# A change to a kernel

A Trainium2 kernel in Tile. Each change is traced through the code before it is run; then its result is given, and at the end why.

## The inputs

From the reference program:

~~~python
D_MODEL = 1024
BATCH = 1
SEQ = 512
DEPTH = 2
CTX_LEN = 256
GRID_W = 64
HEAD_DIM = 64
A_HEADS = 8
A_KV_HEADS = 2
A_GROUP = A_HEADS // A_KV_HEADS
A_WINDOW = 128
A_BLOCK = 128
B_HEADS = 4
NA_ROWS = 8
NA_COLS = 16
NA_QCOLS = 16
C_HEADS = 4
C_Q_RANK = 256
C_KV_RANK = 128
C_NOPE = 64
C_ROPE = 32
C_V = 64
C_BLOCK = 128
MIX_WIDTH = A_HEADS * HEAD_DIM + B_HEADS * HEAD_DIM + C_HEADS * C_V
IN_WIDTHS = (A_HEADS * HEAD_DIM, A_KV_HEADS * HEAD_DIM, A_KV_HEADS * HEAD_DIM,
             B_HEADS * HEAD_DIM, B_HEADS * HEAD_DIM, B_HEADS * HEAD_DIM,
             C_Q_RANK, C_KV_RANK, C_ROPE)
IN_WIDTH = (A_HEADS + 2 * A_KV_HEADS + 3 * B_HEADS) * HEAD_DIM + C_Q_RANK + C_KV_RANK + C_ROPE
D_FF = 4 * D_MODEL
N_MOD = 6
ROPE_BASE = 10000.0
EPS = 1e-6
NEG_INF = -1e30
kernel_name = 'hybrid_dit_parallel_head_groups'
_drawn_inputs = setup_inputs
def setup_inputs(seed: int = 0) -> dict:
    key = jax.random.key(seed)
    ks = jax.random.split(key, 19)
    def nrm(k, shape, s):
        return jax.random.normal(k, shape, jnp.float32) * s
    def gain(k, shape):
        return 1.0 + 0.1 * jax.random.normal(k, shape, jnp.float32)
    return {
        'x': nrm(ks[0], (BATCH, SEQ, D_MODEL), 1.0),
        'c': nrm(ks[1], (BATCH, D_MODEL), 1.0),
        'ctx': nrm(ks[2], (BATCH, CTX_LEN, D_MODEL), 1.0),
        'c_ctx': nrm(ks[3], (D_MODEL,), 1.0),
        'w_ada': nrm(ks[4], (DEPTH, D_MODEL, N_MOD * D_MODEL), 0.5 * D_MODEL ** -0.5),
        'b_ada': nrm(ks[5], (DEPTH, N_MOD * D_MODEL), 0.02),
        'norm1_g': gain(ks[6], (DEPTH, D_MODEL)),
        'norm2_g': gain(ks[7], (DEPTH, D_MODEL)),
        'w_in': nrm(ks[8], (DEPTH, D_MODEL, IN_WIDTH), D_MODEL ** -0.5),
        'attn_sink': nrm(ks[9], (DEPTH, A_HEADS), 0.5),
        'na_rpb': nrm(ks[10], (DEPTH, B_HEADS, 2 * NA_ROWS - 1, 2 * NA_COLS - 1), 0.2),
        'mla_q_norm_g': gain(ks[11], (DEPTH, C_Q_RANK)),
        'mla_w_uq': nrm(ks[12], (DEPTH, C_Q_RANK, C_HEADS * (C_NOPE + C_ROPE)), C_Q_RANK ** -0.5),
        'mla_kv_norm_g': gain(ks[13], (DEPTH, C_KV_RANK)),
        'mla_w_ukv': nrm(ks[14], (DEPTH, C_KV_RANK, C_HEADS * (C_NOPE + C_V)), C_KV_RANK ** -0.5),
        'w_out': nrm(ks[15], (DEPTH, MIX_WIDTH, D_MODEL), MIX_WIDTH ** -0.5),
        'w_mlp_in': nrm(ks[16], (DEPTH, D_MODEL, D_FF), D_MODEL ** -0.5),
        'w_mlp_out': nrm(ks[17], (DEPTH, D_FF, D_MODEL), D_FF ** -0.5),
        'final_norm_g': gain(ks[18], (D_MODEL,)),
    }
def setup_inputs(seed=0):
    import zlib
    import numpy as np
    out = dict(_drawn_inputs(seed))
    spreads = {}
    factors = {'norm1_g': 6.081,
     'attn_sink': 8.0,
     'na_rpb': 8.0,
     'mla_q_norm_g': 8.0,
     'mla_w_uq': 2.701,
     'mla_kv_norm_g': 8.0}
    for name, (base, spread) in spreads.items():
        noise = np.random.default_rng([zlib.crc32(name.encode()), seed]).standard_normal(out[name].shape)
        drawn = base * np.exp(spread * noise) if base else spread * noise
        out[name] = __import__('jax').numpy.asarray(drawn.astype(out[name].dtype))
    for name, factor in factors.items():
        out[name] = (out[name] * factor).astype(out[name].dtype)
    return out
~~~

## The kernel

This version passes the check below. Parts that the changes do not touch are left out, as marked.

~~~python
import numpy as np
from contextlib import ExitStack
import concourse.bass as bass
import concourse.tile as tile
from concourse import mybir
from concourse._compat import with_exitstack
F32 = mybir.dt.float32
F32R = mybir.dt.float32r
AF = mybir.ActivationFunctionType
ALU = mybir.AluOpType
AX = mybir.AxisListType
PSUM = bass.MemoryType.PSUM
DRAM = bass.MemoryType.DRAM
P = 128
D = 1024
SEQ = 512
CTX = 256
DEPTH = 2
GRID_W = 64
D_FF = 4096
KC = D // P
# ... lines 22 to 28 stand in the diff
    x_in, ctx_in, cT, w_ada, brow, g1T, g2T, w_in, sinkb, rpbx, qgT, kvgT,
    w_uq, w_ukv, w_out, w_mlp_in, w_mlp_out, fgain,
    ident_in, ropeA, ropeC, maskA_in, maskB_in, out,
):
    nc = tc.nc
    V, A, G, T = nc.vector, nc.scalar, nc.gpsimd, nc.tensor
    cp = ctx.enter_context(tc.tile_pool(name="cp", bufs=1))
    sb = ctx.enter_context(tc.tile_pool(name="sb", bufs=1))
    pp = ctx.enter_context(tc.tile_pool(name="pp", bufs=1, space=PSUM))
    dp = ctx.enter_context(tc.tile_pool(name="dp", bufs=1, space=DRAM))
    def bc(ap):
# ... lines 40 to 59 stand in the diff
        return t_
    ct = const([KC, 32], cT, "ct")
    ident = const([P], ident_in, "ident")
    xt = []
    for t in range(6):
        t_ = cp.tile([P, D], F32, name=f"x{t}")
        src = x_in[t * P:(t + 1) * P, :] if t < 4 else ctx_in[(t - 4) * P:(t - 3) * P, :]
        nc.sync.dma_start(t_, src)
        xt.append(t_)
    g1 = const([DEPTH, KC], g1T.rearrange("l p k -> p l k"), "g1")
    g2 = const([DEPTH, KC], g2T.rearrange("l p k -> p l k"), "g2")
    qg = const([DEPTH, 2], qgT.rearrange("l p k -> p l k"), "qg")
    kvg = const([DEPTH, 1], kvgT.rearrange("l p k -> p l k"), "kvg")
    sink = const([DEPTH, 8], sinkb.rearrange("l p h -> p l h"), "sink")
    nsink = cp.tile([P, DEPTH, 8], F32, name="nsink")
# ... lines 75 to 141 stand in the diff
        V.tensor_scalar(r, ss, 1.0 / n, EPS, ALU.mult, ALU.add)
        G.tensor_tensor(r, r, mhalf[:, 0:ss.shape[1]], ALU.pow)
        return r
    def norm_xn(tiles):
        ss = small(2 * len(tiles), "ss", 4)
        xn = []
        for i, t in enumerate(tiles):
            pr = (page(512, name="xn"), page(512, name="xn"))
            for h in range(2):
                A.activation(pr[h], xt[t][:, h * 512:(h + 1) * 512], AF.Square,
                             accum_out=ss[:, 2 * i + h:2 * i + h + 1])
# ... lines 153 to 161 left out
    def norm_T(groups, l, which):
        xns = [norm_xn(g) for g in groups]
        cols = mod_cols(l, which)
        ntok = P * sum(len(g) for g in groups)
        hh, hl = [], []
        for k in range(KC):
            hi = page(ntok, F32R, "hh")
            lo = page(ntok, F32R, "hl")
            off = 0
            for g, xn in zip(groups, xns):
                n = P * len(g)
                pt = ps_t()
# ... lines 174 to 180 stand in the diff
                        a_, s_ = cols(k, w)
                        V.tensor_scalar(tf[:, c0:c1], pt[:, c0:c1], a_, s_, ALU.mult, ALU.add)
                A.copy(hi[:, off:off + n], tf)
                G.tensor_tensor(lo[:, off:off + n], tf, bc(hi[:, off:off + n]), ALU.subtract)
                off += n
            hh.append(hi)
            hl.append(lo)
        return hh, hl
    def load_split(src, shape):
        raw = raw_tile(shape)
        for dst_sl, s_ in src:
            nc.sync.dma_start(raw[dst_sl], s_)
        hi = w_tile(shape, "wh")
        lo = w_tile(shape, "wl")
        A.copy(hi, raw)
        V.tensor_tensor(lo, raw, bc(hi), ALU.subtract)
        return hi, lo
    ALLP = slice(None)
    def w3(l, c0, n, k0, nk):
        return w_in[l, k0 * P:(k0 + nk) * P, c0:c0 + n].rearrange("(k p) c -> p k c", p=P)
    def feat_chunk(l, h, c0, ntok):
        hh, hl = h
        wh, wl = load_split([(ALLP, w3(l, c0, P, 0, KC))], [KC, P])
        segs = [(0, 512)] if ntok == 512 else [(0, 384), (384, 384)]
        res = []
        for s0, n in segs:
            ps = ps_d()
            for k in range(KC):
                T.matmul(ps[:, :n], wh[:, k, :], hh[k][:, s0:s0 + n], start=(k == 0), stop=False)
                T.matmul(ps[:, :n], wh[:, k, :], hl[k][:, s0:s0 + n], start=False, stop=False)
                T.matmul(ps[:, :n], wl[:, k, :], hh[k][:, s0:s0 + n], start=False, stop=(k == KC - 1))
            res.append((ps, s0, n))
        return res
# ... lines 214 to 227 stand in the diff
                continue
            nx = min(512, s0 + n) - s0
            r0, nr = s0 // GRID_W, nx // GRID_W
            dst = t_[:, 0:512].rearrange("p (b r c) -> p r b c", b=4, r=8)[:, r0:r0 + nr]
            A.activation(dst, ps[:, :nx].rearrange("p (r b c) -> p r b c", b=4, c=16), AF.Copy, scale=scale)
            if nx < n:
                A.activation(t_[:, s0 + nx:s0 + n], ps[:, nx:n], AF.Copy, scale=scale)
        return t_
    H0, H1 = slice(0, 64), slice(64, 128)
    def stack_q(t_, n):
        outs = []
        for own, oth in ((H0, H1), (H1, H0)):
            q_ = page(n, F32R, "qs")
            A.copy(q_[own], t_[own])
            V.tensor_tensor(q_[oth], t_[own], bc(q_[own]), ALU.subtract)
            outs.append(q_)
        return outs
    def dup_k(t_, n):
        outs = []
        for own, oth in ((H0, H1), (H1, H0)):
            kh = page(n, F32R, "kh")
            kl = page(n, F32R, "kl")
            A.copy(kh[own], t_[own])
            A.copy(kh[oth], t_[own])
            V.tensor_tensor(kl[own], t_[own], bc(kh[own]), ALU.subtract)
            V.tensor_copy(kl[oth], bc(kl[own]))
            outs.append((kh, kl))
        return outs
    def tok_major(t_):
        v_ = page(768, name="vtok")
        for b0, nb in ((0, 4), (4, 2)):
            pt = ps_t()
            for b in range(nb):
                T.transpose(pt[:, b * P:(b + 1) * P], t_[:, (b0 + b) * P:(b0 + b + 1) * P], ident)
            V.tensor_copy(v_[:, b0 * P:(b0 + nb) * P], pt[:, :nb * P])
        return v_
    evac_flip = [0]
    def evac_copy(dst, src):
        evac_flip[0] ^= 1
        if evac_flip[0]:
            A.copy(dst, src)
        else:
            V.tensor_copy(dst, src)
    def att_unit(rows, vap, put, sinkcols=None):
        m = [small(4, "m0", 6), small(4, "m1", 6)]
        sm = small(4, "sm", 6)
# ... lines 274 to 280 stand in the diff
                ps = ps_s()
                np_ = len(row["passes"])
                for j, (lh, rh) in enumerate(row["passes"]):
                    T.matmul(ps[:, :n], lh, rh[:, c0:c0 + n], start=(j == 0), stop=(j == np_ - 1))
                dst = p_[:, off:off + n]
                acc = m[i % 2][:, r:r + 1]
                if mask is None:
                    V.tensor_scalar(dst, ps[:, :n], 0.0, init, ALU.add, ALU.min, accum_out=acc)
                else:
                    src = ps[:, :n]
                    if len(mask.shape) == 3:
                        nb = mask.shape[1]
                        src = src.rearrange("p (b c) -> p b c", b=nb)
# ... lines 294 to 309 left out
        for r, p_ in enumerate(pts):
# ... lines 311 to 324 left out
        pv = ps_v()
        for i, kb in enumerate(order):
# ... lines 327 to 330 left out
            pt = ps_t()
            for r in range(4):
                if have[r]:
                    T.transpose(pt[:, r * P:(r + 1) * P], pts[r][:, pos[r][kb]:pos[r][kb] + P], ident)
            pT = sb.tile([P, 512], F32, tag="pT", name="pT", bufs=3)
            if qb - qa == 2:
                evac_copy(pT, pt)
            else:
                evac_copy(pT.rearrange("p (h q) -> p h q", h=2)[:, :, qa * P:qb * P],
                          pt.rearrange("p (h q) -> p h q", h=2)[:, :, qa * P:qb * P])
            for hs in range(2):
                T.matmul(pv[64 * hs:64 * hs + 64, qa * P:qb * P], vap(kb, hs),
                         pT[:, (2 * hs + qa) * P:(2 * hs + qb) * P],
                         start=(i == 0), stop=(i == len(order) - 1), tile_position=(0, 64 * hs))
        put(pv)
    def nsink_col(sinkcols, r):
        return sinkcols[1][:, r // 2, r % 2:r % 2 + 1]
    def put_split(src, hi, lo):
        A.copy(hi, src)
        V.tensor_tensor(lo, src, bc(hi), ALU.subtract)
    def w_out_part(l, OT, chunks, tiles, gates):
        for dh in range(2):
            cs = slice(dh * 512, (dh + 1) * 512)
            ws = []
            for i in range(0, len(chunks), 2):
                c = chunks[i]
                if c < 4:
                    src = [((slice(64 * h, 64 * h + 64), ALLP, ALLP),
                            w_out[l, h * 256 + c * 64:h * 256 + c * 64 + 128, cs].rearrange("(j p) n -> p j n", p=64))
                           for h in range(2)]
                else:
                    src = [(ALLP, w_out[l, c * P:(c + 2) * P, cs].rearrange("(j p) n -> p j n", p=P))]
                ws.append(load_split(src, [2, 512]))
            for t in tiles:
                ps = ps_d()
                ts_ = slice(t * P, (t + 1) * P)
                n = len(chunks)
                for i, c in enumerate(chunks):
                    wh, wl = ws[i // 2]
                    oh, ol = OT[c]
                    T.matmul(ps, oh[:, ts_], wh[:, i % 2, :], start=(i == 0), stop=False)
                    T.matmul(ps, oh[:, ts_], wl[:, i % 2, :], start=False, stop=False)
                    T.matmul(ps, ol[:, ts_], wh[:, i % 2, :], start=False, stop=(i == n - 1))
# ... lines 374 to 380 stand in the diff
    rC = cp.tile([96, 2, 512], F32, name="ropeC")
    nc.sync.dma_start(rC, ropeC)
    maskA = const([3, P], maskA_in, "maskA")
# ... lines 384 to 456 stand in the diff
            sc_ = (sink[:, l, :].rearrange("p (g j) -> p g j", g=2)[:, :, 2 * jp:2 * jp + 2],
                   nsink[:, l, :].rearrange("p (g j) -> p g j", g=2)[:, :, 2 * jp:2 * jp + 2])
            for n in range(4 if last else 6):
                rows = []
                for i, hd in enumerate(heads):
                    q_ = QA[hd][:, n * P:(n + 1) * P]
                    kh, kl = KA[i // 2]
                    segs = [(512, 256, None)]
                    if n < 4:
                        b0, b1 = max(n - 1, 0), min(n + 1, 3)
                        m0 = b0 - (n - 1)
                        segs.append((b0 * P, (b1 - b0 + 1) * P, maskA[:, m0:m0 + b1 - b0 + 1, :]))
                    rows.append(dict(passes=[(q_, kh), (q_, kl)], segs=segs))
                def put(pv, n=n, jp=jp):
# ... lines 471 to 478 stand in the diff
            hi = page(768, F32R, "cth")
            lo = page(768, F32R, "ctl")
            gcol = qg[:, l, b:b + 1] if b < 2 else kvg[:, l, 0:1]
            for t0, nt in ((0, 4), (4, 2)):
                if last and b < 2 and t0 == 4:
                    continue
                pt = ps_t()
# ... lines 486 to 492 stand in the diff
            cT_.append((hi, lo))
        R = slice(64, 96)
        krf = page(768, name="krf")
        for t0, nt in ((0, 4), (4, 2)):
            pt = ps_t()
            for i in range(nt):
                T.transpose(pt[0:32, i * P:(i + 1) * P], craw[t0 + i][:, 384:416], ident)
# ... lines 500 to 506 stand in the diff
            lo = page(n, F32R, "upl")
            if perm:
                r_ = raw.rearrange("p (h s c) -> p s h c", h=4, s=2)
                A.copy(hi.rearrange("p (s h c) -> p s h c", h=4, s=2), r_)
                V.tensor_tensor(lo.rearrange("p (s h c) -> p s h c", h=4, s=2), r_,
                                bc(hi).rearrange("p (s h c) -> p s h c", h=4, s=2), ALU.subtract)
                return hi, lo
            A.copy(hi, raw)
            V.tensor_tensor(lo, raw, bc(hi), ALU.subtract)
# ... lines 516 to 520 left out
        for tt in range(6):
            ps = ps_d()
            ts_ = slice(tt * P, (tt + 1) * P)
            o_ = ps[:, :256]
# ... lines 525 to 530 left out
        for p_ in range(2):
            QC, KCp = [], []
            kres = []
            for s0 in (0, 384):
                ps = ps_d()
                sl = slice(s0, s0 + 384)
                l0, l1 = ukv[0][:, p_ * P:(p_ + 1) * P], ukv[1][:, p_ * P:(p_ + 1) * P]
                T.matmul(ps[:, :384], l0, ckh[:, sl], start=True, stop=False)
                T.matmul(ps[:, :384], l1, ckh[:, sl], start=False, stop=False)
# ... lines 540 to 546 stand in the diff
                V.tensor_copy(kh[H0], kf[H0])
                V.tensor_tensor(kl[H0], kf[H0], bc(kh[H0]), ALU.subtract)
                A.copy(kh[R], krf[R])
                V.tensor_tensor(kl[R], krf[R], bc(kh[R]), ALU.subtract)
                KCp.append((kh, kl))
# ... lines 552 to 558 stand in the diff
                    for kc in range(2):
                        cw = slice(kc * 384 + hd * 96, kc * 384 + hd * 96 + 96)
                        T.matmul(ps[S96, :n], uq[0][:, cw], cT_[kc][0][:, sl], start=(kc == 0), stop=False)
                        T.matmul(ps[S96, :n], uq[1][:, cw], cT_[kc][0][:, sl], start=False, stop=False)
                        T.matmul(ps[S96, :n], uq[0][:, cw], cT_[kc][1][:, sl], start=False, stop=(kc == 1))
                    A.activation(qf[S96, sl], ps[S96, :n], AF.Copy, scale=cscale)
                rope(qf, S96, rC, SHUF8)
                qh, ql = page(nq, F32R, "qch"), page(nq, F32R, "qcl")
                A.copy(qh[S96], qf[S96])
# ... lines 568 to 570 left out
            for u in range(2 if last else 3):
                rows = []
                for i in range(2):
                    for n in (2 * u, 2 * u + 1):
                        qs_ = slice(n * P, (n + 1) * P)
                        qh, ql = QC[i]
                        kh, kl = KCp[i]
                        segs = [(512, 256, None)]
                        if n < 4:
                            segs.append((0, 512, None))
                        rows.append(dict(passes=[(qh[S96, qs_], kh[S96]), (ql[S96, qs_], kh[S96]),
                                                 (qh[S96, qs_], kl[S96])], segs=segs))
                def put(pv, u=u, p_=p_):
                    oh, ol = OT[6 + p_]
                    put_split(pv[:, :256], oh[:, u * 256:(u + 1) * 256], ol[:, u * 256:(u + 1) * 256])
# ... lines 586 to 639 stand in the diff
            for c in range(GS):
                f0 = (g * GS + c) * P
                wh, wl = load_split(
                    [(ALLP, w_mlp_in[l, :, f0:f0 + P].rearrange("(k p) f -> p k f", p=P))], [KC, P])
                uh = page(ntok, F32R, "uh")
                ul = page(ntok, F32R, "ul")
                for s0, n in halves:
                    sl = slice(s0, s0 + n)
                    ps = ps_d()
                    for k in range(KC):
# ... lines 650 to 656 stand in the diff
                    V.tensor_tensor(ul[:, sl], r_, bc(uh[:, sl]), ALU.subtract)
                us[g, c] = (uh, ul)
        def mlp2(g):
# ... lines 660 to 668 stand in the diff
                        [(ALLP, w_mlp_out[l, f0:f0 + 2 * P, cs].rearrange("(j p) n -> p j n", p=P))], [2, 512])
                    for cc in range(2):
                        c = c2 + cc
                        uh, ul = us[g, c]
                        for t, a_ in enumerate(acc):
                            ts_ = slice(t * P, (t + 1) * P)
                            T.matmul(a_, uh[:, ts_], wh[:, cc, :], start=(c == 0), stop=False)
                            T.matmul(a_, uh[:, ts_], wl[:, cc, :], start=False, stop=False)
                            T.matmul(a_, ul[:, ts_], wh[:, cc, :], start=False, stop=(c == GS - 1))
                for t, a_ in enumerate(acc):
                    resid(a_, t, dh, gates)
        NG = D_FF // (GS * P)
        mlp1(0)
        for g in range(NG):
# ... lines 683 to 691 stand in the diff
        for h_ in range(2):
            A.activation(o_[h_], xt[t][:, h_ * 512:(h_ + 1) * 512], AF.Square, accum_out=ss[:, h_:h_ + 1])
        s2 = small(1, "ss2", 4)
        V.tensor_tensor(s2, ss[:, 0:1], ss[:, 1:2], ALU.add)
        r = rstat(s2, D)
        for h_ in range(2):
            if t == 0:
                fg_ = page(512, name="fg")
                nc.sync.dma_start(fg_, fgain[0:1, h_ * 512:(h_ + 1) * 512].partition_broadcast(P))
# ... lines 701 to 706 left out
def _consts():
# ... lines 708 to 730 left out
    qi = (np.arange(P) % 16)[:, None]
    kj = (np.arange(P) % 16)[None, :]
    ok = [kj >= qi - 8, kj >= qi + 8, (kj >= qi - 8) & (kj <= qi + 7), kj <= qi - 9, kj <= qi + 7]
    maskB = np.stack([np.where(o, 0.0, BIG).astype(f) for o in ok], axis=1)
    return ident, ropeA, ropeC, maskA, maskB
def _layout(inp):
    f = np.float32
    L = DEPTH
    c, cc = inp["c"], inp["c_ctx"]
# ... lines 740 to 747 stand in the diff
    def colT(g, n):
        return np.ascontiguousarray(g.reshape(L, n, P).transpose(0, 2, 1))
    sinkb = np.ascontiguousarray(np.broadcast_to(inp["attn_sink"][:, None, :], (L, P, 8)))
    q = np.arange(P)
    qr, qi = q // 16, q % 16
    d3, k = np.meshgrid(np.arange(3) - 1, np.arange(P), indexing="ij")
    kr, kj = (k // 16).reshape(-1), (k % 16).reshape(-1)
    dl = d3.reshape(-1)
    dr = kr[None, :] - qr[:, None] + 7
    dc = 16 * dl[None, :] + kj[None, :] - qi[:, None] + 15
    inside = (dc >= 0) & (dc <= 30)
    rp = inp["na_rpb"]
    rpbx = np.where(inside, rp[:, :, dr, np.clip(dc, 0, 30)], f(0.0)).astype(f)
    ident, ropeA, ropeC, maskA, maskB = _consts()
    return dict(
        x=inp["x"][0], ctx=inp["ctx"][0], cT=cT, w_ada=inp["w_ada"], brow=brow,
        g1T=colT(inp["norm1_g"], KC), g2T=colT(inp["norm2_g"], KC), w_in=inp["w_in"], sinkb=sinkb,
        rpbx=np.ascontiguousarray(rpbx), qgT=colT(inp["mla_q_norm_g"], 2), kvgT=colT(inp["mla_kv_norm_g"], 1),
# ... lines 766 to 768 left out
def kernel(**inputs):
# ... lines 770 to 776 left out
    for name, a in arrs.items():
        a = np.ascontiguousarray(a)
        arrays[f"in_{name}_dram"] = a
        args.append(nc.dram_tensor(f"in_{name}_dram", a.shape, _mybir.dt.from_np(a.dtype), kind="ExternalInput").ap())
# ... lines 781 to 786 left out
~~~

## The check

Each version is built for the chip and then run in the instruction-level simulator with its race detector on. The run must end, and the outputs must be finite and agree with the reference within bounds. A version can fail by a data race, a semaphore race, a deadlock, NaN or inf, wrong values, a read of memory that it has not written, or a refusal by the build. The simulator fills memory that was never written with NaN and refuses most reads of bytes that still belong to an earlier tile. Tile gives a tile its slot at its first write; tiles of one tag take their slots in the order in which the code first writes them, while other ready work may be reordered; a deadlock over slots is found when the kernel is built.

## Change 1, to the kernel above

~~~diff
--- before.py
+++ after.py
@@ -22,7 +22,7 @@
 EPS = 1e-6
 BIG = 1e30
 HUGE = 3e38
-NPAGES = 46
+NPAGES = 33
 @with_exitstack
 def hybrid_dit_kernel(
     ctx: ExitStack, tc: tile.TileContext,
@@ -40,20 +40,26 @@
         return ap.bitcast(F32)
     def page(n, dt=F32, name="pgf"):
         return sb.tile([P, n], dt, tag="pg", name=name, bufs=NPAGES)
+    def temp(n, dt=F32, name="tmp"):
+        return sb.tile([P, n], dt, tag="tm", name=name, bufs=4)
+    def prob(n, name="prob"):
+        return sb.tile([P, n], F32, tag="pr", name=name, bufs=8)
     def raw_tile(shape):
         return sb.tile([P] + shape, F32, tag="raw", name="raw", bufs=3)
     def w_tile(shape, name):
-        return sb.tile([P] + shape, F32R, tag="w4", name=name, bufs=6)
+        return sb.tile([P] + shape, F32R, tag="w4", name=name, bufs=5)
     def small(n, tag, bufs):
         return sb.tile([P, n], F32, tag=tag, name=tag, bufs=bufs)
     def ps_d():
         return pp.tile([P, 512], F32, tag="d", name="psd", bufs=2)
     def ps_s():
-        return pp.tile([P, 512], F32, tag="s", name="pss", bufs=3)
+        return pp.tile([P, 512], F32, tag="s", name="pss", bufs=2)
     def ps_t():
         return pp.tile([P, 512], F32, tag="t", name="pst", bufs=2)
     def ps_v():
         return pp.tile([P, 512], F32, tag="v", name="psv", bufs=1)
+    def ps_a():
+        return pp.tile([P, 512], F32, tag="a", name="psa", bufs=1)
     def const(shape, src, name):
         t_ = cp.tile([P] + shape, F32, name=name)
         nc.sync.dma_start(t_, src)
@@ -75,67 +81,74 @@
     V.tensor_scalar(nsink, sink, -1.0, None, ALU.mult)
     mhalf = cp.tile([P, 16], F32, name="mhalf")
     V.memset(mhalf, -0.5)
-    ce = cp.tile([P, KC, 32], F32, name="ce")
-    A.activation(ce, ct, AF.Exp, scale=-1.0)
+    ce = temp(KC * 32, name="ce")
+    cf = ct.rearrange("p k c -> p (k c)")
+    A.activation(ce, cf, AF.Exp, scale=-1.0)
     V.tensor_scalar(ce, ce, 1.0, None, ALU.add)
     V.reciprocal(ce, ce)
-    V.tensor_tensor(ct, ct, ce, ALU.mult)
+    V.tensor_tensor(cf, cf, ce, ALU.mult)
     modT = {}
     gdram = {}
-    def ada(l, rnd):
-        ps = ps_v()
+    def ada_steps(l, m):
+        ps = ps_a()
         for k in range(KC):
-            for h in range(2):
-                raw = raw_tile([1024])
-                c0 = rnd * 2048 + h * 1024
-                nc.sync.dma_start(raw, w_ada[l, k * P:(k + 1) * P, c0:c0 + 1024])
-                for j in range(2):
-                    r0 = 32 * (2 * h + j)
-                    T.matmul(ps[r0:r0 + 32, :], ct[:, k, :], raw[:, j * 512:(j + 1) * 512],
-                             start=(k == 0), stop=(k == KC - 1), tile_position=(0, r0))
-        br = page(512, name="brow")
-        nc.sync.dma_start(br, brow[l, rnd])
-        ar = page(512, name="ar")
-        V.tensor_tensor(ar, ps, br, ALU.add)
-        pt = ps_t()
-        for q in range(4):
+            raw = raw_tile([D])
+            nc.sync.dma_start(raw, w_ada[l, k * P:(k + 1) * P, m * D:(m + 1) * D])
+            for j in range(4):
+                T.matmul(ps[32 * j:32 * j + 32, :256], ct[:, k, :], raw[:, j * 256:(j + 1) * 256],
+                         start=(k == 0), stop=(k == KC - 1), tile_position=(0, 32 * j))
+            yield
+        br = temp(256, name="brow")
+        nc.sync.dma_start(br, brow[l, m])
+        ar = temp(256, name="ar")
+        V.tensor_tensor(ar, ps[:, :256], br, ALU.add)
+        if m in (2, 5):
+            gd = dp.tile([2, D], F32, name=f"gate{l}_{m}")
+            for j in range(4):
+                nc.sync.dma_start(gd[:, j * 256:(j + 1) * 256], ar[32 * j:32 * j + 2, :])
+            gdram[l, m] = gd
+            return
+        pt = ps_a()
+        for q in range(2):
             T.transpose(pt[:, q * P:(q + 1) * P], ar[:, q * P:(q + 1) * P], ident)
-        m = cp.tile([P, 4, 4, 2], F32, name=f"mod{l}_{rnd}")
-        V.tensor_copy(m, pt.rearrange("p (q j w) -> p q j w", q=4, j=4)[:, :, :, 0:2])
-        modT[l, rnd] = m
-        if rnd == 0:
-            return
-        j0 = 0 if rnd == 1 else 2
-        gd = dp.tile([2, D], F32, name=f"gate{l}_{rnd}")
-        for jj in range(2):
-            r0 = 32 * (j0 + jj)
-            nc.sync.dma_start(gd[:, jj * 512:(jj + 1) * 512], ar[r0:r0 + 2, :])
-        gdram[l, rnd] = gd
-    def load_gate(l, rnd, nw):
+        mt = cp.tile([P, 4, 2, 2], F32, name=f"mod{l}_{m}")
+        V.tensor_copy(mt.rearrange("p j q w -> p q j w"),
+                      pt[:, :256].rearrange("p (q j w) -> p q j w", q=2, j=4)[:, :, :, 0:2])
+        modT[l, m] = mt.rearrange("p j q w -> p (j q) w")
+    def ada_all():
+        for l in range(DEPTH):
+            for m in range(6):
+                yield from ada_steps(l, m)
+                ada_done.add((l, m))
+    ada_done = set()
+    ada_it = ada_all()
+    def pump(n):
+        for _ in range(n):
+            if next(ada_it, 0) == 0:
+                return
+    def pump_until(l, m):
+        while (l, m) not in ada_done:
+            if next(ada_it, 0) == 0:
+                return
+    def load_gate(l, m, nw):
+        pump_until(l, m)
         tiles = {}
         for w in range(nw):
             for dh in range(2):
-                g_ = page(512, name="gate")
+                g_ = sb.tile([P, 512], F32, tag="gate", name="gate", bufs=4)
                 nc.sync.dma_start(
-                    g_, gdram[l, rnd][w:w + 1, dh * 512:(dh + 1) * 512].partition_broadcast(P))
+                    g_, gdram[l, m][w:w + 1, dh * 512:(dh + 1) * 512].partition_broadcast(P))
                 tiles[w, dh] = g_
         return tiles
-    amul = {}
     def mod_cols(l, which):
-        if which == 1:
-            sc, scj, sh, shj, g_ = modT[l, 0], 2, modT[l, 0], 0, g1
-        else:
-            sc, scj, sh, shj, g_ = modT[l, 2], 0, modT[l, 1], 2, g2
-        if (l, which) not in amul:
-            a_ = cp.tile([P, 2, 2, 4], F32, name=f"am{l}_{which}")
-            for w in range(2):
-                V.scalar_tensor_tensor(
-                    a_[:, w], sc[:, :, scj:scj + 2, w].rearrange("p q j -> p j q"), 1.0,
-                    g_[:, l, :].rearrange("p (j q) -> p j q", j=2), ALU.add, ALU.mult)
-            amul[l, which] = a_
-        a_ = amul[l, which]
+        m, g_ = (0, g1) if which == 1 else (3, g2)
+        pump_until(l, m + 1)
+        sh, sc = modT[l, m], modT[l, m + 1]
+        a_ = cp.tile([P, 2, KC], F32, name=f"am{l}_{which}")
+        for w in range(2):
+            V.scalar_tensor_tensor(a_[:, w], sc[:, :, w], 1.0, g_[:, l, :], ALU.add, ALU.mult)
         def cols(k, w):
-            return a_[:, w, k // 4, k % 4:k % 4 + 1], sh[:, k % 4, shj + k // 4, w:w + 1]
+            return a_[:, w, k:k + 1], sh[:, k, w:w + 1]
         return cols
     def rstat(ss, n):
         r = small(ss.shape[1], "rst", 4)
@@ -174,7 +187,7 @@
                 for i in range(len(g)):
                     T.transpose(pt[:, i * P:(i + 1) * P],
                                 xn[i][k // 4][:, (k % 4) * P:(k % 4 + 1) * P], ident)
-                tf = page(n, name="tf")
+                tf = temp(n, name="tf")
                 nx = P * sum(1 for t in g if t < 4)
                 for w, (c0, c1) in enumerate(((0, nx), (nx, n))):
                     if c1 > c0:
@@ -214,14 +227,14 @@
     SHUF16 = [i ^ 16 for i in range(32)]
     SHUF8 = [i ^ 8 for i in range(32)]
     def rope(t_, rows, tab, mask):
-        sh = page(512, name="shuf")
+        sh = temp(512, name="shuf")
         V.stream_shuffle(sh[rows], t_[rows, 0:512], mask)
         V.tensor_tensor(sh[rows], sh[rows], tab[rows, 1, :], ALU.mult)
         G.tensor_tensor(t_[rows, 0:512], t_[rows, 0:512], tab[rows, 0, :], ALU.mult)
         V.tensor_tensor(t_[rows, 0:512], t_[rows, 0:512], sh[rows], ALU.add)
     def evac_raw(res, scale, perm):
         n_all = sum(n for _, _, n in res)
-        t_ = page(n_all, name="qkraw")
+        t_ = temp(n_all, name="qkraw")
         for ps, s0, n in res:
             if not perm:
                 A.activation(t_[:, s0:s0 + n], ps[:, :n], AF.Copy, scale=scale)
@@ -274,7 +287,7 @@
         pts = []
         for r, row in enumerate(rows):
             w_ = sum(s[1] for s in row["segs"])
-            p_ = page(w_, name="prob")
+            p_ = prob(w_)
             off = 0
             init = HUGE if sinkcols is None else nsink_col(sinkcols, r)
             for i, (c0, n, mask) in enumerate(row["segs"]):
@@ -374,7 +387,7 @@
                 resid(ps, t, dh, gates)
     def resid(ps, t, dh, gates):
         cs = slice(dh * 512, (dh + 1) * 512)
-        tmp = page(512, name="tmp")
+        tmp = temp(512, name="tmp")
         V.tensor_tensor(tmp, ps, gates[0 if t < 4 else 1, dh], ALU.mult)
         G.tensor_tensor(xt[t][:, cs], xt[t][:, cs], tmp, ALU.add)
     rA = const([2, 512], ropeA, "ropeA")
@@ -384,73 +397,82 @@
     maskB = const([5, P], maskB_in, "maskB")
     for l in range(DEPTH):
         last = l == DEPTH - 1
-        if l == 0:
-            ada(l, 0)
         h = norm_T([[0, 1, 2], [3, 4, 5]], l, 1)
         hh, hl = h
         nq = SEQ if last else SEQ + CTX
         otiles = range(4) if last else range(6)
-        res = feat_chunk(l, h, 512, 768)
-        t_ = evac_raw(res, 1.0, False)
-        rope(t_, ALLP, rA, SHUF16)
-        KA = dup_k(t_, 768)
-        res = feat_chunk(l, h, 640, 768)
-        t_ = evac_raw(res, 1.0, False)
-        VA = tok_major(t_)
-        QA = {}
-        for c in (0, 2, 1, 3):
-            res = feat_chunk(l, h, c * P, nq)
-            t_ = evac_raw(res, -0.125, False)
-            rope(t_, ALLP, rA, SHUF16)
-            QA[2 * c], QA[2 * c + 1] = stack_q(t_, nq)
-        if l == 0:
-            ada(0, 1)
-            ada(0, 2)
-        QB, KB, VB = {}, {}, []
-        for p_ in range(2):
-            res = feat_chunk(l, h, 1024 + p_ * P, 768)
-            t_ = evac_raw(res, 1.0, True)
-            KB[2 * p_], KB[2 * p_ + 1] = dup_k(t_, 768)
-            res = feat_chunk(l, h, 768 + p_ * P, nq)
-            t_ = evac_raw(res, -0.125, True)
-            QB[2 * p_], QB[2 * p_ + 1] = stack_q(t_, nq)
-            res = feat_chunk(l, h, 1280 + p_ * P, 768)
-            VB.append(tok_major(evac_raw(res, 1.0, True)))
-        cps = [ps_d(), ps_d(), ps_s(), ps_s(), ps_s(), ps_v()]
-        for k0 in range(0, KC, 2):
-            wh, wl = load_split([(ALLP, w3(l, 1536, 416, k0, 2))], [2, 416])
-            for kk in range(2):
-                k = k0 + kk
-                for tt in range(6):
-                    c0 = 256 if (last and tt >= 4) else 0
-                    ts_ = slice(tt * P, (tt + 1) * P)
-                    o_ = cps[tt][:, c0:416]
-                    T.matmul(o_, hh[k][:, ts_], wh[:, kk, c0:], start=(k == 0), stop=False)
-                    T.matmul(o_, hh[k][:, ts_], wl[:, kk, c0:], start=False, stop=False)
-                    T.matmul(o_, hl[k][:, ts_], wh[:, kk, c0:], start=False, stop=(k == KC - 1))
-        craw = []
-        ssc = small(12, "ssc", 1)
-        if last:
-            V.memset(ssc, 1.0)
-        for tt in range(6):
-            c0 = 256 if (last and tt >= 4) else 0
-            t_ = page(416, name="craw")
-            evac_copy(t_[:, c0:], cps[tt][:, c0:416])
-            jk = page(256, name="junk")
-            if c0 == 0:
-                A.activation(jk, t_[:, 0:256], AF.Square, accum_out=ssc[:, tt:tt + 1])
-            A.activation(jk[:, :P], t_[:, 256:384], AF.Square, accum_out=ssc[:, 6 + tt:7 + tt])
-            craw.append(t_)
-        rq = rstat(ssc[:, 0:6], 256)
-        rk = rstat(ssc[:, 6:12], 128)
-        for tt in range(6):
-            if not (last and tt >= 4):
-                V.tensor_scalar(craw[tt][:, 0:256], craw[tt][:, 0:256], rq[:, tt:tt + 1], None, ALU.mult)
-            V.tensor_scalar(craw[tt][:, 256:384], craw[tt][:, 256:384], rk[:, tt:tt + 1], None, ALU.mult)
         OT = {}
         def new_ot(c):
             OT[c] = (page(nq, F32R, "oth"), page(nq, F32R, "otl"))
-        for jp in range(2):
+        QB, KB, VB = {}, {}, {}
+        def proj_B(p_):
+            t_ = evac_raw(feat_chunk(l, h, 1024 + p_ * P, 768), 1.0, True)
+            KB[2 * p_], KB[2 * p_ + 1] = dup_k(t_, 768)
+            pump(npump)
+            t_ = evac_raw(feat_chunk(l, h, 768 + p_ * P, nq), -0.125, True)
+            QB[2 * p_], QB[2 * p_ + 1] = stack_q(t_, nq)
+            pump(npump)
+            VB[p_] = tok_major(evac_raw(feat_chunk(l, h, 1280 + p_ * P, 768), 1.0, True))
+            pump(npump)
+        def att_B(p_):
+            new_ot(4 + p_)
+            bias = []
+            for i in range(2):
+                rp = temp(384, name="rpb")
+                nc.sync.dma_start(rp, rpbx[l, 2 * p_ + i])
+                b_ = page(640, name="bias").rearrange("p (b c) -> p b c", b=5)
+                rp3 = rp.rearrange("p (b c) -> p b c", b=3)
+                V.scalar_tensor_tensor(b_[:, 1:4], rp3, -1.0, maskB[:, 1:4], ALU.mult, ALU.add)
+                for e in (0, 4):
+                    V.scalar_tensor_tensor(b_[:, e], rp3[:, 1], -1.0, maskB[:, e], ALU.mult, ALU.add)
+                bias.append(b_)
+            for u in range(2 if last else 3):
+                rows = []
+                for i in range(2):
+                    for n in (2 * u, 2 * u + 1):
+                        q_ = QB[2 * p_ + i][:, n * P:(n + 1) * P]
+                        kh, kl = KB[2 * p_ + i]
+                        segs = [(512, 256, None)]
+                        if n < 4:
+                            b0, b1 = max(n - 1, 0), min(n + 1, 3)
+                            if n == 0:
+                                mk = bias[i][:, 0:4:3]
+                            elif n == 3:
+                                mk = bias[i][:, 1:5:3]
+                            else:
+                                mk = bias[i][:, 1:4]
+                            segs.append((b0 * P, (b1 - b0 + 1) * P, mk))
+                        rows.append(dict(passes=[(q_, kh), (q_, kl)], segs=segs))
+                def put(pv, u=u, p_=p_):
+                    oh, ol = OT[4 + p_]
+                    if u == 2:
+                        put_split(pv[:, :256], oh[:, 512:768], ol[:, 512:768])
+                        return
+                    src = pv[:, :256].rearrange("p (b r c) -> p b r c", b=2, r=8)
+                    for bb in range(2):
+                        dh_ = oh[:, 0:512].rearrange("p (r b c) -> p b r c", b=4, c=16)[:, 2 * u + bb]
+                        dl_ = ol[:, 0:512].rearrange("p (r b c) -> p b r c", b=4, c=16)[:, 2 * u + bb]
+                        put_split(src[:, bb], dh_, dl_)
+                att_unit(rows, lambda kb, hs: VB[p_][:, kb * P + 64 * hs:kb * P + 64 * hs + 64], put)
+        QA = {}
+        def proj_AK():
+            res = feat_chunk(l, h, 512, 768)
+            t_ = evac_raw(res, 1.0, False)
+            rope(t_, ALLP, rA, SHUF16)
+            KA.extend(dup_k(t_, 768))
+            pump(npump)
+            res = feat_chunk(l, h, 640, 768)
+            t_ = evac_raw(res, 1.0, False)
+            VA.append(tok_major(t_))
+            pump(npump)
+        def proj_AQ(jp):
+            for c in (jp, jp + 2):
+                res = feat_chunk(l, h, c * P, nq)
+                t_ = evac_raw(res, -0.125, False)
+                rope(t_, ALLP, rA, SHUF16)
+                QA[2 * c], QA[2 * c + 1] = stack_q(t_, nq)
+                pump(npump)
+        def att_A(jp):
             for j in (2 * jp, 2 * jp + 1):
                 new_ot(j)
             heads = [2 * jp, 2 * jp + 1, 4 + 2 * jp, 5 + 2 * jp]
@@ -471,8 +493,51 @@
                     for jj in range(2):
                         oh, ol = OT[2 * jp + jj]
                         put_split(pv[:, jj * P:(jj + 1) * P], oh[:, n * P:(n + 1) * P], ol[:, n * P:(n + 1) * P])
-                att_unit(rows, lambda kb, hs: VA[:, kb * P + 64 * hs:kb * P + 64 * hs + 64], put, sc_)
-        gates = load_gate(l, 1, 1 if last else 2)
+                att_unit(rows, lambda kb, hs: VA[0][:, kb * P + 64 * hs:kb * P + 64 * hs + 64], put, sc_)
+        KA, VA = [], []
+        npump = 2
+        proj_B(0)
+        att_B(0)
+        proj_B(1)
+        att_B(1)
+        proj_AK()
+        proj_AQ(0)
+        att_A(0)
+        gates = load_gate(l, 2, 1 if last else 2)
+        w_out_part(l, OT, [4, 5], otiles, gates)
+        proj_AQ(1)
+        att_A(1)
+        cps = [ps_d(), ps_d(), ps_s(), ps_s(), ps_t(), ps_t()]
+        for k0 in range(0, KC, 2):
+            wh, wl = load_split([(ALLP, w3(l, 1536, 416, k0, 2))], [2, 416])
+            for kk in range(2):
+                k = k0 + kk
+                for tt in range(6):
+                    c0 = 256 if (last and tt >= 4) else 0
+                    ts_ = slice(tt * P, (tt + 1) * P)
+                    o_ = cps[tt][:, c0:416]
+                    T.matmul(o_, hh[k][:, ts_], wh[:, kk, c0:], start=(k == 0), stop=False)
+                    T.matmul(o_, hh[k][:, ts_], wl[:, kk, c0:], start=False, stop=False)
+                    T.matmul(o_, hl[k][:, ts_], wh[:, kk, c0:], start=False, stop=(k == KC - 1))
+        craw = []
+        ssc = small(12, "ssc", 1)
+        if last:
+            V.memset(ssc, 1.0)
+        for tt in range(6):
+            c0 = 256 if (last and tt >= 4) else 0
+            t_ = page(416, name="craw")
+            evac_copy(t_[:, c0:], cps[tt][:, c0:416])
+            jk = temp(256, name="junk")
+            if c0 == 0:
+                A.activation(jk, t_[:, 0:256], AF.Square, accum_out=ssc[:, tt:tt + 1])
+            A.activation(jk[:, :P], t_[:, 256:384], AF.Square, accum_out=ssc[:, 6 + tt:7 + tt])
+            craw.append(t_)
+        rq = rstat(ssc[:, 0:6], 256)
+        rk = rstat(ssc[:, 6:12], 128)
+        for tt in range(6):
+            if not (last and tt >= 4):
+                V.tensor_scalar(craw[tt][:, 0:256], craw[tt][:, 0:256], rq[:, tt:tt + 1], None, ALU.mult)
+            V.tensor_scalar(craw[tt][:, 256:384], craw[tt][:, 256:384], rk[:, tt:tt + 1], None, ALU.mult)
         w_out_part(l, OT, [0, 1, 2, 3], otiles, gates)
         cT_ = []
         for b in range(3):
@@ -486,7 +551,7 @@
                 for i in range(nt):
                     T.transpose(pt[:, i * P:(i + 1) * P], craw[t0 + i][:, b * P:(b + 1) * P], ident)
                 sl = slice(t0 * P, (t0 + nt) * P)
-                tf = page(nt * P, name="tf")
+                tf = temp(nt * P, name="tf")
                 V.tensor_scalar(tf, pt[:, :nt * P], gcol, None, ALU.mult)
                 A.copy(hi[:, sl], tf)
                 G.tensor_tensor(lo[:, sl], tf, bc(hi[:, sl]), ALU.subtract)
@@ -500,7 +565,7 @@
             A.copy(krf[R, t0 * P:(t0 + nt) * P], pt[0:32, :nt * P])
         rope(krf, R, rC, SHUF8)
         def page_split(src, n, perm=False):
-            raw = page(n, name="upraw")
+            raw = temp(n, name="upraw")
             nc.sync.dma_start(raw, src) if len(src.shape) == 2 else nc.sync.dma_start(
                 raw.rearrange("p (k c) -> p k c", k=src.shape[1]), src)
             hi = page(n, F32R, "uph")
@@ -540,7 +605,7 @@
                 T.matmul(ps[:, :384], l0, ckl[:, sl], start=False, stop=True)
                 kres.append((ps, sl))
             for i in range(2):
-                kf = page(768, name="kf")
+                kf = temp(768, name="kf")
                 for ps, sl in kres:
                     A.copy(kf[H0, sl], ps[64 * i:64 * i + 64, :384])
                 kh, kl = page(768, F32R, "kch"), page(768, F32R, "kcl")
@@ -552,7 +617,7 @@
             S96 = slice(0, 96)
             for i in range(2):
                 hd = 2 * p_ + i
-                qf = page(nq, name="qf")
+                qf = temp(nq, name="qf")
                 for s0, n in qsegs:
                     ps = ps_d()
                     sl = slice(s0, s0 + n)
@@ -586,54 +651,13 @@
                 att_unit(rows, lambda kb, hs: VC[kb // 3][:, (kb % 3) * 256 + (2 * p_ + hs) * 64:
                                                           (kb % 3) * 256 + (2 * p_ + hs) * 64 + 64], put)
         w_out_part(l, OT, [6, 7], otiles, gates)
-        for p_ in range(2):
-            new_ot(4 + p_)
-            bias = []
-            for i in range(2):
-                rp = page(384, name="rpb")
-                nc.sync.dma_start(rp, rpbx[l, 2 * p_ + i])
-                b_ = page(640, name="bias").rearrange("p (b c) -> p b c", b=5)
-                rp3 = rp.rearrange("p (b c) -> p b c", b=3)
-                V.scalar_tensor_tensor(b_[:, 1:4], rp3, -1.0, maskB[:, 1:4], ALU.mult, ALU.add)
-                for e in (0, 4):
-                    V.scalar_tensor_tensor(b_[:, e], rp3[:, 1], -1.0, maskB[:, e], ALU.mult, ALU.add)
-                bias.append(b_)
-            for u in range(2 if last else 3):
-                rows = []
-                for i in range(2):
-                    for n in (2 * u, 2 * u + 1):
-                        q_ = QB[2 * p_ + i][:, n * P:(n + 1) * P]
-                        kh, kl = KB[2 * p_ + i]
-                        segs = [(512, 256, None)]
-                        if n < 4:
-                            b0, b1 = max(n - 1, 0), min(n + 1, 3)
-                            if n == 0:
-                                mk = bias[i][:, 0:4:3]
-                            elif n == 3:
-                                mk = bias[i][:, 1:5:3]
-                            else:
-                                mk = bias[i][:, 1:4]
-                            segs.append((b0 * P, (b1 - b0 + 1) * P, mk))
-                        rows.append(dict(passes=[(q_, kh), (q_, kl)], segs=segs))
-                def put(pv, u=u, p_=p_):
-                    oh, ol = OT[4 + p_]
-                    if u == 2:
-                        put_split(pv[:, :256], oh[:, 512:768], ol[:, 512:768])
-                        return
-                    src = pv[:, :256].rearrange("p (b r c) -> p b r c", b=2, r=8)
-                    for bb in range(2):
-                        dh_ = oh[:, 0:512].rearrange("p (r b c) -> p b r c", b=4, c=16)[:, 2 * u + bb]
-                        dl_ = ol[:, 0:512].rearrange("p (r b c) -> p b r c", b=4, c=16)[:, 2 * u + bb]
-                        put_split(src[:, bb], dh_, dl_)
-                att_unit(rows, lambda kb, hs: VB[p_][:, kb * P + 64 * hs:kb * P + 64 * hs + 64], put)
-        w_out_part(l, OT, [4, 5], otiles, gates)
         groups = [[0, 1], [2, 3]] if last else [[0, 1, 2], [3, 4, 5]]
         hh, hl = norm_T(groups, l, 2)
         ntok = 512 if last else 768
         halves = [(0, ntok // 2), (ntok // 2, ntok // 2)]
         if last:
             halves = [(0, 512)]
-        gates = load_gate(l, 2, 1 if last else 2)
+        gates = load_gate(l, 5, 1 if last else 2)
         GS = 4
         us = {}
         def mlp1(g):
@@ -650,7 +674,7 @@
                         T.matmul(ps[:, :n], wh[:, k, :], hh[k][:, sl], start=(k == 0), stop=False)
                         T.matmul(ps[:, :n], wh[:, k, :], hl[k][:, sl], start=False, stop=False)
                         T.matmul(ps[:, :n], wl[:, k, :], hh[k][:, sl], start=False, stop=(k == KC - 1))
-                    r_ = page(n, name="relu")
+                    r_ = prob(n, name="relu")
                     A.activation(r_, ps[:, :n], AF.Relu)
                     A.activation(uh[:, sl], r_, AF.Square)
                     G.tensor_tensor(r_, r_, r_, ALU.mult)
@@ -660,9 +684,9 @@
             for dh in range(2):
                 cs = slice(dh * 512, (dh + 1) * 512)
                 if last:
-                    acc = [ps_s(), ps_s(), ps_s(), ps_v()]
+                    acc = [ps_s(), ps_s(), ps_v(), ps_a()]
                 else:
-                    acc = [ps_s(), ps_s(), ps_s(), ps_t(), ps_t(), ps_v()]
+                    acc = [ps_s(), ps_s(), ps_v(), ps_a(), ps_t(), ps_t()]
                 for c2 in range(0, GS, 2):
                     f0 = (g * GS + c2) * P
                     wh, wl = load_split(
@@ -683,9 +707,6 @@
             if g + 1 < NG:
                 mlp1(g + 1)
             mlp2(g)
-        if not last:
-            for rnd in range(3):
-                ada(l + 1, rnd)
     for t in range(4):
         ss = small(2, "ss", 4)
         o_ = [page(512, name="of"), page(512, name="of")]
@@ -740,8 +761,8 @@
     cT = np.zeros((P, KC, 32), f)
     cT[:, :, 0] = c.reshape(KC, P).T
     cT[:, :, 1] = cc.reshape(KC, P).T
-    brow = np.zeros((L, 3, P, 512), f)
-    bb = inp["b_ada"].reshape(L, 3, 4, 512)
+    brow = np.zeros((L, 6, P, 256), f)
+    bb = inp["b_ada"].reshape(L, 6, 4, 256)
     for j in range(4):
         brow[:, :, 32 * j] = bb[:, :, j]
         brow[:, :, 32 * j + 1] = bb[:, :, j]
~~~

### Trace

1. Diff in order.
 - `NPAGES` goes from 46 to 33.
 - New tags appear: `tm` (4), `pr` (8), `gate` (4) and PSUM `a` (1). `w4` drops to 5 and PSUM `s` to 2.
 - `ce` moves to `temp`, with `cf` as a flat view of `ct`.
 - `ada` becomes the generator `ada_steps`/`ada_all`, driven by `pump` and `pump_until`. The gates get new `gdram` keys, and `mod_cols` is reworked.
 - `tf`, `shuf`, `qkraw`, `tmp`, `junk`, `upraw`, `kf`, `qf` and `rpb` move to `tm`. `prob` and `relu` move to `pr`.
 - The layer body is reordered into `proj_B`, `att_B`, `proj_AK`, `proj_AQ` and `att_A`. `cps` takes two tiles each of `d`, `s` and `t`.
 - `mlp2` accumulators take `ps_a()`. The trailing `ada(l + 1, rnd)` is removed. `brow` becomes (L, 6, P, 256).

2. SBUF space. Pages fall by 13 × 3072 = 39936 bytes per partition, `w4` by 4096 and `ce` by 1024, which is 45056 freed. Added are `tm` 4 × 3072 = 12288, `pr` 8 × 3072 = 24576 and `gate` 4 × 2048 = 8192, which is 45056. The mod tiles shrink from 6 × 128 to 8 × 64 bytes. The total does not grow.

3. PSUM. d 2 + s 2 + t 2 + v 1 + a 1 = 8 tiles of 2 KiB. The Trainium skill's PSUM page gives 8 banks of 2 KiB per partition, so this fits exactly.

4. Do 33 pages suffice? `hh` and `hl` hold 16. `proj_B(0)` adds 4 + 2 + 1 = 7, the bias 2 and OT 2, so 27; after `att_B(0)` 18 remain. `proj_B(1)` and `att_B(1)` peak at 29 and leave 20. `proj_AK` adds 5 (25), `proj_AQ(0)` adds 4 (29), and the first `put` of `att_A(0)` adds 4: exactly 33. The Q pages then go (29), and `w_out_part(l, OT, [4, 5], ...)` frees 4 (25). `proj_AQ(1)` and `att_A(1)` climb to 33 again. After them 24 remain and six `craw` make at most 30. In the MLP, 16 + `mlp1(0)` 8 + `mlp1(1)` 8 = 32. `norm_T` needs at most 12 + 16 = 28. It closes with no page to spare.

5. `tm` with four slots: `qkraw` and `shuf` overlap as two, `brow` and `ar` as two, and each pump comes after `dup_k`, `stack_q` or `tok_major` has finished with `t_`. `att_B` consumes each `rp` at once. No chain needs a fifth slot.

6. Are the ada layouts consistent? `brow` row 32j of round m holds columns j·256 to j·256+255, matching `raw[:, j * 256:(j + 1) * 256]`. Feature (j, q, p) sits at j·256 + q·128 + p, so k = 2j + q, which `"p (j q) w"` yields. The gate DMA writes `gd[:, j * 256:(j + 1) * 256]` from rows 32j and 32j+1. The four matmuls per step write separate 32-partition quadrants, so each start clears only its own quadrant, as the Trainium skill's PSUM page describes the zero region. This is consistent.

7. `cps`: six live tiles from d, s and t. No transpose and no pump lies between their first and last writes, so nothing asks for a third tile of those tags meanwhile.

8. Tag `a` has one slot. Where does the generator stop relative to `mlp2`? `ada_all` runs `yield from ada_steps(l, m)`, then `ada_done.add((l, m))`, and does not yield there; it enters the next `ada_steps`, calls `ps_a()`, issues the k = 0 matmuls and only then yields. So `pump_until(l, m)` returns with round m finished and the next round opened by one of its eight chunks.

9. Counting `next` calls for layer 0, eight chunks per round. `mod_cols` with `pump_until(0, 1)` reaches 17: (0,0) and (0,1) done, (0,2) opened. `proj_B` twice adds 12 (29), `proj_AK` 4 (33), `proj_AQ(0)` 4 (37). `load_gate(0, 2)` finds its round done. `proj_AQ(1)` gives 41: (0,4) done, (0,5) opened. The second `norm_T` needs (0,4), already done. `load_gate(l, 5, ...)` pumps to call 49: (0,5) done and (1,0) opened with its k = 0 matmuls written into its `ps_a` tile.

10. Does anything close that tile before `mlp2`? The MLP code in the diff and in print contains no `pump`. The next one is layer 1's `mod_cols`, `pump_until(1, 1)`, after all of layer 0's MLP. Chunks k = 1 to 7 and the `ar` read of (1,0) are therefore later in the code than `acc = [ps_s(), ps_s(), ps_v(), ps_a(), ps_t(), ps_t()]`. The `ps_a` in `acc` needs the only slot of tag `a`, still owned by (1,0).

11. Could those later chunks be scheduled ahead, as ready work, and free the slot? Each needs a `raw` tile, and `raw` tiles are first written in code order over 3 slots. Ahead of (1,0)'s k = 1 stand the raws of every remaining `load_split`: four for `mlp2(0)`, then all those of the later groups. Each such raw frees only after `A.copy(hi, raw)` and the `lo` subtraction, which need `w4` slots (5 in all). The first `mlp2(0)` pair `wh, wl` is held because its matmul into `acc[3]` cannot start. `w4` fills, the copies stop, the three raws stay occupied, and (1,0)'s k = 1 DMA never gets a slot. The cycle is closed: `acc[3]` waits for (1,0), (1,0) waits for raw, raw waits for `w4`, and `w4` waits for `acc[3]`.

12. Do the earlier rounds suffer the same? Before `mlp2`, only `ada_steps` uses tag `a`. There `pt = ps_a()` comes after `ar` has read the first tile, so it closes. In layer 1, `pump_until(1, 5)` exhausts the generator and leaves nothing open.

13. Weighing. Space, page count, layouts and PSUM banks close; the page peak of 33 is tight but met. The half-open (1,0) accumulator across layer 0's `mlp2` is fixed by trace order and by in-order `raw` slots, independent of timing. The expected outcome is a slot deadlock found when the kernel is built.

Verdict before the run: it deadlocks (chance of passing: 4 in 100).

### Result

The version deadlocked.

~~~text
DeadlockException: Deadlock detected!
Tile wl_5480 (needed by I-5482, InstTensorTensor from kernel.py::209) is waiting for a slot of tag 'w4' of pool 'sb' (bufs=5); all of that tag's slots are held by wh_5371, wh_5413, wh_5479, wl_5372, wl_5414.
Tile psa_5366 (needed by I-5384, InstMatmult from kernel.py::699) is waiting for a slot of tag 'a' of pool 'pp' (bufs=1); all of that tag's slots are held by psa_4804.
Tile raw_5647 (needed by I-5648, InstDMACopy from kernel.py::205) is waiting for a slot of tag 'raw' (without tag= or offset=, a tile's tag is its name) of pool 'sb' (bufs=3); all of that tag's slots are held by raw_5477, raw_5519, raw_5579.
Tile pst_5475 (needed by I-5495, InstMatmult from kernel.py::699) is waiting for a slot of tag 't' of pool 'pp' (bufs=2); all of that tag's slots are held by pst_5367, pst_5368.
If the tiles on a line above must be live at the same time, raise bufs= for their tag or give some of them another tag.
  line 804, in kernel: with _tile.TileContext(nc) as tc:
~~~

## Trying a fix

Steps 8 to 11 found it: psa_5366 is `acc[3]` and waits for psa_4804, the round (1, 0) left open; the five w4 holders and three raw holders are step 11's cycle. `ada_all` must stop at the boundary after `ada_done.add((l, m))`, which mends every `pump_until`.

~~~diff
--- before.py
+++ after.py
@@ -121,4 +121,5 @@
                 yield from ada_steps(l, m)
                 ada_done.add((l, m))
+                yield
     ada_done = set()
     ada_it = ada_all()
~~~

A round now takes nine calls. Layer 0 reaches 18, then 42 after `proj_AQ(1)`, 45 in the second `mod_cols`, and 54 in `load_gate(l, 5, ...)`, exactly the end of (0, 5). Layer 1 likewise ends at 108, so no ada tile is open in either MLP. The gate round 2 is finished before its load. No tile is added, but the exact peak of 33 pages and the four `tm` slots remain untried risks, as do the values after the MLP. Chance of passing: 87 in 100.

The patched version passed the check.

The run confirms that no slot wait stays unmet, that the values hold in simulation, and that 33 pages and four `tm` slots are enough for the build; the patched version was not run on a chip. The patch cures the fault and adds no wait. It gives up one thing: a finishing call no longer opens the next round, so each round takes one call more, and the later rounds start later by one call for every round before them. The forecast's 18, 42, 45, 54 and 108 recount correctly, and no other printed place needs mending.

## Why change 1 failed

The rule comes from the stated slot order: a tile that holds the only slot of its tag is safe for the next tile of that tag when its closing work stands ahead of that tile in the code and does not depend on anything that waits for the same slot. Where it stands after, it too must not depend on anything that waits for the same slot, such as a slot of another tag whose earlier tiles wait for it.

Before the change, `ada` wrote its `ps_v` tile and read it into `ar` within one call, so no accumulator stayed open when `mlp2` took `ps_v()`.

On a chip. The build stops while the instructions are being ordered, so no program exists and nothing reaches a chip.

The trace in hindsight. Steps 8 to 11 decided it, and they hold: the missing stop between rounds, call 49 opening (1,0), and the `raw`/`w4` chain behind the single slot of tag `a`. The recount agrees: 17 + 12 + 4 + 4 + 4 = 41, then 49. The message's line on `t` is the second half's `acc` waiting for the first half's. The page peak of 33 in step 4 is settled as enough, since the patched version keeps `NPAGES` and those tiles; so are the `tm` slots of step 5 and the layouts of step 6, as far as the check goes. No deciding step rested on left-out lines; the page count of step 4 passes over some, such as the end of `norm_xn`.

To carry over. When work is split into a generator and pumped in pieces, count where the generator stops before each later user of a tag whose slots it may still hold, here the single-slot PSUM tag `a`. A completed round may already have opened the next, whose closing chunks sit behind other tiles of an in-order tag.
